# A change to a kernel

A Trainium2 kernel in raw Bass. Each change is traced through the code before it is run; then its result is given, and at the end why.

## The inputs

From the reference program:

~~~python
D_MODEL = 1024
BATCH = 1
SEQ = 256
DEPTH = 2
GRID_W = 64
CTX_LEN = 256
HEAD_DIM = 64
A_HEADS = 8
A_KV_HEADS = 2
A_WINDOW = 128
A_BLOCK = 128
B_HEADS = 8
NA_ROWS = 8
NA_COLS = 16
QA_W = A_HEADS * HEAD_DIM
KVA_W = A_KV_HEADS * HEAD_DIM
QKVB_W = B_HEADS * HEAD_DIM
EVEN_SPLITS = (QA_W, QA_W + KVA_W, QA_W + 2 * KVA_W, QA_W + 2 * KVA_W + QKVB_W, QA_W + 2 * KVA_W + 2 * QKVB_W)
EVEN_IN = QA_W + 2 * KVA_W + 3 * QKVB_W
EVEN_OUT = (A_HEADS + B_HEADS) * HEAD_DIM
C_HEADS = 16
C_Q_RANK = 384
C_KV_RANK = 256
C_NOPE = 64
C_ROPE = 32
C_V = 64
C_IN = C_Q_RANK + C_KV_RANK + C_ROPE
C_OUT = C_HEADS * C_V
Q_BLOCK = 128
D_FF = 4 * D_MODEL
N_EVEN = (DEPTH + 1) // 2
N_ODD = DEPTH // 2
ROPE_THETA = 10000.0
NORM_EPS = 1e-6
NEG_INF = -1e30
DEPTH_2 = 1
EPS = 1e-6
DN_HEADS = 4
DN_DK = 128
DN_DV = 128
DN_KEY = DN_HEADS * DN_DK
DN_VAL = DN_HEADS * DN_DV
DN_CONV = 3
CHUNK = 64
SC_WIDTH = 512
SC_CONV = 3
FN_GROUPS = 4
FN_GROUP_DIM = 128
N_BRANCH = 3
def setup_inputs(seed=0):
    out = dict(first_inputs(seed))
    for name, value in second_inputs(seed + 1).items():
        if name != "x":
            out[name + "_2"] = value
    return out
def setup_inputs(seed=0):
    import zlib
    import numpy as np
    out = dict(_drawn_inputs(seed))
    spreads = {}
    factors = {'norm_mix': 6.616,
     'a_q_norm': 8.0,
     'a_k_norm': 8.0,
     'a_sink': 8.0,
     'b_q_norm': 8.0,
     'b_k_norm': 8.0,
     'b_rpb': 8.0,
     'o_qa_norm': 8.0,
     'o_kva_norm': 6.375,
     'o_qn_nope': 8.0,
     'o_qn_rope': 8.0,
     'o_kn_nope': 8.0,
     'o_kn_rope': 8.0,
     'ctx_2': 52.552,
     'c_ctx_2': 64.0,
     'b_mod_2': 4.518,
     'norm1_g_2': 8.0,
     'dn_a_log_2': 3.57,
     'dn_dt_bias_2': 2.796,
     'dn_onorm_g_2': 200.0,
     'b_gate_2': 22.071,
     'norm2_g_2': 64.0,
     'final_g_2': 28.005,
     'w_fn_out_2': 5.574}
    for name, (base, spread) in spreads.items():
        noise = np.random.default_rng([zlib.crc32(name.encode()), seed]).standard_normal(out[name].shape)
        drawn = base * np.exp(spread * noise) if base else spread * noise
        out[name] = jnp.asarray(drawn.astype(out[name].dtype))
    for name, factor in factors.items():
        out[name] = (out[name] * factor).astype(out[name].dtype)
    return out
~~~

## The kernel

This version passes the check below. Parts that the changes do not touch are left out, as marked.

~~~python
from contextlib import ExitStack
import numpy as np
import concourse.bass as bass
from concourse import mybir
F32 = mybir.dt.float32
F32R = mybir.dt.float32r
ALU = mybir.AluOpType
ACT = mybir.ActivationFunctionType
AX = mybir.AxisListType
P = 128
D = 1024
DC = D // P
LAT = 256
# ... lines 14 to 18 left out
HD = 64
# ... lines 20 to 23 left out
FF = 4096
FF2 = 2816
DN_HEADS = 4
SIDES = 2
# ... lines 28 to 33 stand in the diff
ADA_BANK = 5
SIDE_BANKS = 6
ADA_WIDE = 32
STRIP = 32
def columns(sizes):
    at, out = 0, {}
# ... lines 40 to 47 left out
     ("gain_cq", 3), ("gain_ckv", 2), ("gain_q96", 1), ("gain_kn", 1), ("gain_kr", 1),
     ("conv_qkv", 36), ("conv_sc", 12), ("a_log", 8), ("dt_bias", 8), ("onorm", 1),
     ("b_gate", 24), ("final_g", 8)])
SHARED, N_SHARED = columns([("ident", P), ("ones", P), ("eps", 1), ("fold", ADA_WIDE)])
# ... lines 52 to 58 stand in the diff
    quarter = half // 2
    inv = 10000.0 ** (-np.arange(quarter, dtype=np.float32) / quarter)
    t = np.arange(LAT)
    cos, sin = np.zeros((dims, LAT)), np.zeros((dims, LAT))
# ... lines 63 to 72 left out
def const_arrays():
    i, j = np.arange(P)[:, None], np.arange(P)[None, :]
    shared = np.zeros((P, N_SHARED), np.float32)
    shared[:, SHARED["ident"]] = i == j
    shared[:, SHARED["ones"]] = 1.0
    shared[:, SHARED["eps"]] = EPS
    shared[:, SHARED["fold"]] = np.tile(np.eye(ADA_WIDE), (P // ADA_WIDE, 1))
    c0 = np.zeros((P, N_C0), np.float32)
    strip, spread = np.arange(STRIP)[None, :], (i % STRIP == j // HD).astype(np.float32)
    c0[:, C0["avg"]], c0[:, C0["spread"]] = (i // HD == strip) / HD, spread
    cos, sin, swap = rope_tables(HD)
    c0[:, C0["cos"]], c0[:, C0["sin"]] = np.tile(cos, (2, 1)), np.tile(sin, (2, 1))
    c0[:, C0["rot"]] = np.kron(np.eye(2), swap).T
    scale = HD ** 0.5
    q, k = np.arange(LAT)[:, None], np.arange(LAT)[None, :]
    window = np.where(np.abs(q - k) <= 128, 0.0, MASKED * scale)
    first = np.clip(q % GRID - 8, 0, GRID - 16)
    near = np.where((k % GRID >= first) & (k % GRID < first + 16), 0.0, MASKED * scale)
# ... lines 91 to 93 left out
    c1[:, C1["avg"]], c1[:, C1["spread"]] = (i // HD == strip) / HD, spread
    mean = np.zeros((P, STRIP))
    mean[:64, 0], mean[64:96, 1] = 1 / 64, 1 / 32
    c1[:, C1["avg96"]], c1[:, C1["spread96"]] = mean, spread[:, :MLA_QK]
# ... lines 98 to 102 left out
    rot[64:96, 64:96] = swap.T
    c1[:, C1["rot96"]] = rot
    c2 = np.zeros((P, N_C2), np.float32)
    c2[:, C2["until0"]], c2[:, C2["until1"]] = i <= j, i >= j
# ... lines 107 to 115 stand in the diff
    c2[:, C2["dft_tok"]] = tok.reshape(2, P, 2 * LAT).transpose(1, 0, 2).reshape(P, 4 * LAT)
    ang = 2 * np.pi * ((i * j) % P) / P
    c2[:, C2["dft_cos"]], c2[:, C2["dft_nsin"]] = np.cos(ang) / P ** 0.5, -np.sin(ang) / P ** 0.5
    return {"shared": shared, "c0": c0, "c1": c1, "c2": c2}
# ... lines 120 to 130 left out
def build(nc, dram, out):
    with ExitStack() as ctx:
        def sb(name, *shape):
            return ctx.enter_context(nc.sbuf_tensor(name, [P, *shape], F32))
        sems = {}
        def sem(name):
            if name not in sems:
                sems[name] = ctx.enter_context(nc.semaphore(name))
            return sems[name]
# ... lines 140 to 147 left out
        consts = sb("consts", N_C2)
# ... lines 149 to 161 left out
        ident = shared[:, SHARED["ident"]]
# ... lines 163 to 167 left out
        def k0(name):
            s = C0[name]
            return consts[:, c0_at + s.start:c0_at + s.stop]
        def k1(name):
            s = C1[name]
            return consts[:, c1_at + s.start:c1_at + s.stop]
        def k2(name):
            return consts[:, C2[name]]
        def carve():
            at = [0]
            def take(*shape):
                n = int(np.prod(shape))
# ... lines 180 to 182 left out
                if len(shape) == 1:
                    return a
                if len(shape) == 2:
                    return a.rearrange("p (a b) -> p a b", b=shape[1])
                return a.rearrange("p (a b c) -> p a b c", b=shape[1], c=shape[2])
# ... lines 188 to 195 left out
        probT.append(consts[:, N_C0 + N_C1:N_C0 + N_C1 + TOK])
# ... lines 197 to 209 left out
        def split_tensor(name, *shape, at=None):
            n = int(np.prod(shape))
# ... lines 212 to 215 left out
            t = nc.alloc_sbuf_tensor_at(name, [P, *shape], F32R, offset=slab_at + 4 * at)
            return t[:, :, :] if len(shape) == 2 else t[:, :, :, :]
# ... lines 218 to 238 left out
        tail_lo = [split_tensor(f"{name}_lo", 4, LAT, at=DC * TOK + at)
                   for name, at in zip(TAIL, (8192, 9216, 7168))]
        HIDDEN_CHUNKS = {"mlp0": 8, "mlp1": 16, "ffn": FF2 // P}
        take = carve()
        zs = take(4, LAT)
# ... lines 244 to 250 stand in the diff
        fnT = take(4, LAT)
        scb = take(4, LAT)
        Amat = take(4, 512)
        ktok = take(4, 512)
# ... lines 255 to 260 left out
        beta, gl, G, tG, eG, eGL, eKD, nG, nbeG = (take(4, 8) for _ in range(9))
        dtmp = take(3, 4, 8)
        gsum = take(4, 16)
        work = take(12 * 512)
# ... lines 265 to 271 stand in the diff
        Xb, S, KD, VN = ([work[:, (n + d) * 512:(n + d + 1) * 512] for d in range(2)] for n in (0, 2, 4, 7))
        take = carve()
        take(4, LAT)
# ... lines 275 to 286 left out
        def filled(eng, tag):
            b, _, n = groups[tag]
            eng.wait_ge(psum_filled[b], n + 1)
        def drained(eng, tag):
            b, n, _ = groups[tag]
            eng.wait_ge(psum_drained[b], n + 1)
        def bank(tag):
            return banks[groups[tag][0]]
        def free(tag):
            return psum_drained[groups[tag][0]]
        def columns512(a):
            return a.rearrange("p a b -> p (a b)").rearrange("p (k c) -> p k c", c=512)
        def even_units():
            units = []
            for c in range(8):
                for t in range(4):
                    for hf in range(2):
# ... lines 304 to 309 left out
                        elif a:
# ... lines 311 to 343 left out
        def even_items():
            return [dict(tag=("even", i), rows=slice(0, P), w=TOK, avg=k0("avg"), spread=k0("spread"),
                         squares=prob, raw=qk[:, i, :],
                         outs=[(slice(0, P), par("gain_even")[:, i:i + 1], qk[:, i, :])]) for i in range(13)]
        def q_items():
            return [dict(tag=("uq", i), rows=slice(0, MLA_QK), w=LAT, avg=k1("avg96")[0:MLA_QK, :], spread=k1("spread96"),
# ... lines 350 to 352 left out
        def k_items():
            return [dict(tag=("uk", i), rows=slice(0, P), w=TOK, avg=k1("avg"), spread=k1("spread"),
# ... lines 355 to 371 left out
        NORMS = ["mix0", "mlp0", "mix1", "mlp1", "mix2", "ffn", "final"]
        def squared(name, n):
            return sem("norm_sq"), DC * NORMS.index(name) + n
# ... lines 375 to 380 stand in the diff
        def _(pe):
            mm = nc.tensor.matmul
            def open_group(tag, which=None):
                if which is None:
                    g = opened[0]
                    opened[0] += 1
                    b, n = g % MAIN_BANKS, g // MAIN_BANKS
                else:
                    b = SIDE_BANKS + which % 2
                    n = sum(1 for t in groups.values() if t[0] == b)
                groups[tag] = (b, n, n)
                if which is not None:
                    groups[tag] = (b, n, closed[which % 2])
                if n:
                    pe.wait_ge(psum_drained[b], n)
                return banks[b]
            def keep_busy(b, n):
                for _ in range(n):
                    mm(b[:, 0:LAT], ones, shared[:, 0:LAT], start=True, stop=True)
            def close(ins, tag):
                if groups[tag][0] >= SIDE_BANKS:
                    closed[groups[tag][0] - SIDE_BANKS] += 1
                ins.then_inc(psum_filled[groups[tag][0]], 1)
# ... lines 404 to 412 left out
            def product(tag, kc, lhsT, rhs, rows=slice(0, P), width=TOK, before=None, idle=0):
                b = open_group(tag)
                keep_busy(b, idle)
                for k in range(kc):
                    if before:
                        before(k)
                    last = mm(b[rows, 0:width], lhsT(k), rhs(k), start=k == 0, stop=k == kc - 1)
                close(last, tag)
# ... lines 421 to 443 left out
            def split_linear(name, blocks, hi, lo, width, tag, before=None, lead=False, after=None, idle=(0, 0)):
# ... lines 445 to 644 left out
            split_linear("even_in", range(3), h_high, h_low, TOK, lambda m: ("even", m),
                         lambda k, m: pe.wait_ge(sem("mix0_h"), k + 1) if m == 0 else None, lead=True, after=even_steps,
                         idle=(7, 0))
# ... lines 648 to 794 left out
            def tokens_first(name, src, ready):
                for t in range(4):
                    pe.wait_ge(sem(ready), 4)
# ... lines 798 to 803 left out
            split_linear("in2", [1], tag=lambda m: ("k", m), lead=True, idle=(12, 4),
                         before=lambda k, m: pe.wait_ge(sem("mix2_lo"), k + 1) if m == 0 else None, **mix_part(TOK))
            w = take_block("in2_ba", 0)
            b = open_group(("ba", "strips"))
            for k in range(DC):
                pe.wait_ge(sem("mix2_h"), k + 1)
                strip = slice(k % 4 * STRIP, (k % 4 + 1) * STRIP)
                ins = mm(b[strip, :], w[:, k, :], h[:, k, :], start=k < 4, stop=k >= 4)
            close(ins, ("ba", "strips"))
# ... lines 813 to 817 left out
            tokens_first("vt", vT, "v_silu")
# ... lines 819 to 829 left out
            for i in range(8):
# ... lines 831 to 835 left out
                elif i < 6:
                    branch(7, "fu", i - 4)
            pe.wait_ge(sem("g_ready"), 1)
            for t in range(4):
                b = open_group(("G", t))
                mm(b[:, 0:4], k2("until0"), gl[:, t, 0:4], start=True, stop=True)
                mm(b[:, 4:8], k2("until1"), gl[:, t, 4:8], start=True, stop=True)
                close(mm(b[:, 8:16], ones, gl[:, t, :], start=True, stop=True), ("G", t))
            for g in range(4):
                product(("f1", g), 2, lambda k: fu[:, k, g * P:(g + 1) * P],
                        lambda k: k2("dft_tok")[:, k * 512:(k + 1) * 512],
                        before=(lambda k: drained(pe, ("fu", k))) if g == 0 else None)
            for g in range(4):
                drained(pe, ("f1", g))
                b = open_group(("f2", g))
                mm(b[:, 0:LAT], k2("dft_cos"), fAS[:, g % 2, 0:LAT], start=True, stop=False)
                close(mm(b[:, 0:LAT], k2("dft_nsin"), fAS[:, g % 2, LAT:], start=False, stop=True), ("f2", g))
            pe.wait_ge(sem("q_unit"), 4)
            def heads(tag, lhsT, rhs, which=None, opened=False):
                b = bank(tag) if opened else open_group(tag, which)
                for hd in range(DN_HEADS):
                    ins = mm(b[:, hd * P:(hd + 1) * P], lhsT(hd), rhs(hd), start=True, stop=True)
                close(ins, tag)
            def hs(hd):
                return slice(hd * P, (hd + 1) * P)
            def turned(tag, src, idle=0, ready=None):
                b = open_group(tag)
                keep_busy(b, idle)
                if ready:
                    pe.wait_ge(sem(ready[0]), ready[1])
# ... lines 866 to 886 stand in the diff
                b = open_group(("Gb", d, t))
                close(mm(b[:, :], ones, diagG[:, d, :], start=True, stop=True), ("Gb", d, t))
                branch(*((6, "sx") if n < 4 else (4, "sb")), n % 4)
                if d == 0:
                    heads(("kk", t), lambda hd: kT[:, hd, t * P:(t + 1) * P], lambda hd: kT[:, hd, t * P:(t + 1) * P],
                          which=0)
                    if t < 2:
                        heads(("qk", t), lambda hd: kT[:, hd, t * P:(t + 1) * P],
                              lambda hd: qT[:, hd, t * P:(t + 1) * P], which=1)
                if n == 3:
# ... lines 897 to 905 stand in the diff
                def state_read(tag, d, rows):
                    t = SCAN[d][s]
                    heads((tag, d, s), lambda hd: rows[:, hd, t * P:(t + 1) * P], lambda hd: S[d][:, hs(hd)])
                def new_values(d):
# ... lines 910 to 919 stand in the diff
                        drained(pe, ("S", d, s - 1))
                        state_read("ks", d, kT)
                for d in range(2):
                    if SCAN[d][s] < 2:
                        state_read("o1", d, qT)
                    new_values(d)
                for d in range(2):
                    t = SCAN[d][s]
                    drained(pe, ("vn", d, s))
                    if s < 3:
                        pe.wait_ge(sem("KD_ready"), 2 * s + d + 1)
                        heads(("S", d, s), lambda hd: KD[d][:, hs(hd)], lambda hd: VN[d][:, hs(hd)])
                    if t < 2:
                        heads(("o2", d, s), lambda hd: attnT[:, 2 * d + t, hs(hd)], lambda hd: VN[d][:, hs(hd)])
                if s < 3:
                    ada_block()
            def output_turned():
                for t in range(2):
                    pe.wait_ge(sem("o_ready"), t + 1)
                    b = open_group(("oT", t))
                    for hd in range(DN_HEADS):
                        ins = nc.tensor.transpose(b[:, hs(hd)], otok[:, t, hs(hd)], ident)
                    close(ins, ("oT", t))
# ... lines 943 to 959 left out
            split_linear("ffn_in", range(11), lambda k: h_hi[:, k, 0:LAT], lambda k: h_lo[:, k, 0:LAT], LAT,
                         lambda m: ("ffn_in", m), lambda k, m: pe.wait_ge(sem("ffn_h"), k + 1) if m == 0 else None,
                         lead=True, idle=(8, 2))
# ... lines 963 to 1015 left out
        def _(act):
# ... lines 1017 to 1049 left out
            def ada_copy(batch):
# ... lines 1051 to 1053 left out
                A(ada_row, banks[ADA_BANK][:, :], ACT.Copy).then_inc(sem("ada_copied"), 1)
# ... lines 1055 to 1062 left out
            def item_raw(name, i):
# ... lines 1064 to 1069 left out
                A(it["raw"], bank(it["tag"])[it["rows"], 0:it["w"]], ACT.Copy).then_inc(free(it["tag"]), 1)
# ... lines 1071 to 1085 left out
            def copy_out(tag, dst, width=TOK):
                filled(act, tag)
                A(dst, bank(tag)[:, 0:width], ACT.Copy).then_inc(free(tag), 1)
            split = [0]
            def split_until(end):
                while split[0] < end:
# ... lines 1092 to 1099 left out
                    A(split_part(w_hi, q), raw_part(q), ACT.Copy).then_inc(sem("w_hi_ready"), 1)
# ... lines 1101 to 1107 left out
            def mlp(name, width, func, end):
# ... lines 1109 to 1111 left out
                def high(f):
# ... lines 1113 to 1115 left out
                    A(HID[name][0][:, f % keep, :], relu[name][:, f % 3, 0:width], ACT.Copy).then_inc(sem(f"{name}_hidhi"), 1)
# ... lines 1117 to 1133 left out
            def attention(name):
# ... lines 1135 to 1138 left out
                for i in range(n + lag + 2):
# ... lines 1140 to 1152 left out
                    if lag <= i < n + lag:
# ... lines 1154 to 1159 left out
                        A(a["probT"][j % nprobT][:, 0:w], bank(t)[:, 0:w], ACT.Copy).then_inc(free(t), 1)
                    if name == "even" and n < i <= n + PARTS:
                        split_until(split[0] + 1)
                    if name == "even" and i >= lag + 2 and units[i - lag - 2]["last"]:
                        c = units[i - lag - 2]["c"]
                        act.wait_ge(sem("even_pv"), i - lag - 1)
                        A(h_hi[:, c, :], bank(("even", "o", c))[:, :], ACT.Copy).then_inc(sem("even_ohi"), 1)
# ... lines 1167 to 1231 left out
            act.dma_start(consts[:, 0:N_C2], dram["c2"]).then_inc(sem("c2_in"), 16)
# ... lines 1233 to 1269 left out
            for t in range(4):
                filled(act, ("vt", t))
                A(vtok[t], bank(("vt", t))[:, :].rearrange("p (a b) -> p a b", b=LAT), ACT.Copy).then_inc(free(("vt", t)), 1)
            for i in range(9):
# ... lines 1274 to 1280 left out
                if i:
# ... lines 1282 to 1290 left out
                    elif j < 6:
# ... lines 1292 to 1303 left out
            for t in range(4):
                for d in range(2):
                    n = 2 * t + d
                    act.wait_ge(sem("zA"), n + 1)
                    for hd in range(DN_HEADS):
# ... lines 1309 to 1311 left out
                    if t < 2:
                        act.wait_ge(sem("zB"), n + 1)
                        for hd in range(DN_HEADS):
# ... lines 1315 to 1321 left out
            def decayed_keys(d, s):
                t = SCAN[d][s]
                drained(act, ("kt", t))
                if s:
                    filled(act, ("S", d, s - 1))
                for hd in range(DN_HEADS):
                    ins = A(KD[d][:, hd * P:(hd + 1) * P], ktok[:, t, hd * P:(hd + 1) * P], ACT.Copy,
# ... lines 1329 to 1337 stand in the diff
                    filled(act, ("S", 1, 2))
                    split_until(gate_first + 1)
                for d in range(2):
                    if s:
                        filled(act, ("o2" if SCAN[d][s - 1] < 2 else "S", d, s - 1))
                    else:
                        filled(act, ("tt", STEPS - 1))
# ... lines 1345 to 1348 left out
                if s == 2:
                    act.wait_ge(sem("KD_ready"), 6)
                    for c in range(DC):
                        A(gate_hi[:, c, :], h[:, c, 0:LAT], ACT.Copy).then_inc(sem("gate_in_hi"), 1)
# ... lines 1353 to 1355 left out
            for i in range(24):
# ... lines 1357 to 1373 left out
                if i in (5, 8, 18):
# ... lines 1375 to 1382 left out
                    A(tail_hi[n], (scx, fnT, onT)[n], ACT.Copy).then_inc(sem("tail_hi"), 1)
# ... lines 1384 to 1394 left out
        @block.vector
        def _(dve):
# ... lines 1397 to 1483 left out
            def attention(name):
# ... lines 1485 to 1488 left out
                for i in range(n + lag + 3):
# ... lines 1490 to 1530 left out
                    if name == "even":
                        if n < i <= n + PARTS:
                            split_until(split[0] + 1)
                        if i >= lag + 3 and units[i - lag - 3]["last"]:
                            c = units[i - lag - 3]["c"]
                            dve.wait_ge(sem("even_ohi"), c + 1)
                            V.tensor_tensor(o_lo[:, c, :], bank(("even", "o", c))[:, :], h_hi[:, c, :].bitcast(F32),
                                            ALU.subtract).then_inc(free(("even", "o", c)), 1)
# ... lines 1539 to 1552 left out
            def split_norm(name, width, n, at):
                sides = width // LAT
                for c in range(DC + 1):
# ... lines 1556 to 1565 left out
                    if c:
                        for s in range(sides):
                            cols = slice(s * LAT, (s + 1) * LAT)
                            dve.wait_ge(sem(f"{name}_hi"), (c - 1) * sides + s + 1)
# ... lines 1570 to 1790 left out
            link(V.tensor_tensor(dtmp[:, 0], tG, G, ALU.subtract))
# ... lines 1792 to 1796 left out
            def hs(hd):
                return slice(hd * P, (hd + 1) * P)
            def by_head(a):
                return a.rearrange("p (h c) -> p h c", c=P)
            def spread(m):
                return m.unsqueeze(1).to_broadcast([P, DN_HEADS, P])
            def masked_sums(n):
# ... lines 1804 to 1806 left out
                link(V.tensor_tensor(by_head(zA[:, d, :]), by_head(bank(tg)[:, :]), spread(k2(f"off{d}")), ALU.add))
                V.engine_nop().then_inc(sem("zA"), 1)
                if t < 2:
                    link(V.tensor_tensor(by_head(zB[:, d, :]), by_head(bank(tg)[:, :]), spread(k2(f"offT{d}")),
                                         ALU.subtract))
                    V.engine_nop().then_inc(sem("zB"), 1)
                V.engine_nop().then_inc(free(tg), 1)
            def decayed(n):
# ... lines 1815 to 1818 left out
                dst = Amat[:, t, :] if d == 0 else zC
                for hd in range(DN_HEADS):
                    ins = V.scalar_tensor_tensor(out=dst[:, hs(hd)], in0=bank(tk)[:, hs(hd)],
                                                 scalar=beta[:, t, 4 * d + hd:4 * d + hd + 1], in1=zA[:, d, hs(hd)],
                                                 op0=ALU.mult, op1=ALU.mult)
                link(ins)
                if d:
                    V.engine_nop().then_inc(free(tk), 1)
                    V.tensor_tensor(Amat[:, t, :], Amat[:, t, :], zC, ALU.add).then_inc(sem("A_ready"), 1)
                    dve.wait_ge(sem("A_ready"), t + 1)
# ... lines 1829 to 1834 left out
            for n in range(9):
                if n < 8:
                    masked_sums(n)
                if n:
# ... lines 1839 to 1878 stand in the diff
                dve.wait_ge(sem("gate_in_hi"), c + 1)
                V.tensor_tensor(gate_lo[:, c, :], h[:, c, 0:LAT], gate_hi[:, c, :].bitcast(F32), ALU.subtract)\
                    .then_inc(sem("gate_in"), 1)
            for s in range(4):
                def col(a, d, hd):
                    t = SCAN[d][s]
                    return a[:, t, 4 * d + hd:4 * d + hd + 1]
                if s:
                    for d in range(2):
                        filled(dve, ("ks", d, s))
                        dve.wait_ge(sem("BV_ready"), 2 * (s - 1) + d + 1)
                        for hd in range(DN_HEADS):
                            ins = V.scalar_tensor_tensor(out=Xb[d][:, hs(hd)], in0=bank(("ks", d, s))[:, hs(hd)],
                                                         scalar=col(nbeG, d, hd), in1=Xb[d][:, hs(hd)],
                                                         op0=ALU.mult, op1=ALU.add)
# ... lines 1894 to 1898 left out
                for d in range(2):
                    t = SCAN[d][s]
                    if t < 2:
                        filled(dve, ("o1", d, s))
                        for hd in range(DN_HEADS):
                            ins = V.scalar_tensor_tensor(out=otok[:, t, hs(hd)], in0=bank(("o1", d, s))[:, hs(hd)],
                                                         scalar=col(eG, d, hd), in1=otok[:, t, hs(hd)],
                                                         op0=ALU.mult, op1=ALU.add)
# ... lines 1907 to 1914 left out
                for d in range(2):
                    t = SCAN[d][s]
                    if s < 3:
                        filled(dve, ("S", d, s))
                        for hd in range(DN_HEADS):
                            if s == 0:
                                ins = V.tensor_copy(S[d][:, hs(hd)], bank(("S", d, s))[:, hs(hd)])
                            else:
                                ins = V.scalar_tensor_tensor(out=S[d][:, hs(hd)], in0=S[d][:, hs(hd)],
                                                             scalar=col(eGL, d, hd), in1=bank(("S", d, s))[:, hs(hd)],
                                                             op0=ALU.mult, op1=ALU.add)
                        link(ins)
                        V.engine_nop().then_inc(free(("S", d, s)), 1)
                    if t < 2:
                        filled(dve, ("o2", d, s))
                        link(V.tensor_tensor(otok[:, t, :], otok[:, t, :], bank(("o2", d, s))[:, :], ALU.add))
# ... lines 1931 to 1933 left out
            for i in range(24):
                split_until(PART_END[("gate", i)] + PARTS - 1)
                if i == 3:
                    for t in range(2):
                        filled(dve, ("oT", t))
                        V.tensor_copy(onT[:, :, t * P:(t + 1) * P], by_head(bank(("oT", t))[:, :]))\
# ... lines 1940 to 1955 left out
            for at, name in ((8, "sc_out"), (16, "fn_out"), (0, "dn_out")):
                for c in range(DC):
# ... lines 1958 to 1963 left out
                    if name == "dn_out":
                        drained(dve, t)
                        dve.wait_ge(sem("pair_added"), c + 1)
                        V.tensor_tensor(merged[:, c, :], gates[:, c, :], gates[:, 16 + c, :], ALU.add)\
# ... lines 1968 to 1978 left out
        @block.gpsimd
        def _(pool):
            def rope(name, i):
# ... lines 1982 to 1988 left out
                nc.gpsimd.tensor_tensor(acts[i], acts[i], tmp[rows, i % 2, :], ALU.add)\
                    .then_inc(sem(f"{name}_roped"), 1)
                pool.wait_ge(sem(f"{name}_roped"), i + 1)
            def add_squares(name, cols):
                for c in range(1, DC - 1):
# ... lines 1994 to 1996 left out
                    nc.gpsimd.tensor_tensor(sq_sum[:, cols], sq_sum[:, cols], sq[:, c % 2, cols], ALU.add)\
# ... lines 1998 to 2001 left out
            for j, u in enumerate(ATT["even"]["units"]):
                pr = prob[j % len(prob)][:, 0:u["n"]]
                pool.wait_ge(sem("even_inv"), j + 1)
                nc.gpsimd.tensor_tensor(pr, pr, stat[:, 2, j:j + 1].to_broadcast([P, u["n"]]), ALU.mult)\
# ... lines 2006 to 2014 left out
            for hd in range(MLA_HEADS):
                nc.gpsimd.tensor_copy(k1h[64:96, hd, :], krope[64:96, :]).then_inc(sem("kr_copied"), 1)
            add_squares("mlp1", slice(0, LAT))
# ... lines 2018 to 2025 stand in the diff
                if t:
                    filled(pool, ("Gb", d, t - 1))
                nc.gpsimd.tensor_tensor(by_head(diagG[:, d, :]), ident.unsqueeze(1).to_broadcast([P, DN_HEADS, P]),
                                        G[:, t, 4 * d:4 * d + 4].unsqueeze(2).to_broadcast([P, DN_HEADS, P]),
                                        ALU.mult).then_inc(sem("diag"), 1)
            def scaled_values(dst, d, t, name):
                for a in range(2):
                    ins = nc.gpsimd.tensor_tensor(
                        by_head(dst)[:, 2 * a:2 * a + 2, :], vtok[t][:, a, :].rearrange("p (h c) -> p h c", c=P),
                        beta[:, t, 4 * d + 2 * a:4 * d + 2 * a + 2].unsqueeze(2).to_broadcast([P, 2, P]), ALU.mult)
                ins.then_inc(sem(name), 1)
            filled(pool, ("f1", 3))
            pool.wait_ge(sem("gate_parts"), 3)
# ... lines 2039 to 2055 stand in the diff
                    if s > 1:
# ... lines 2057 to 2067 stand in the diff
                nc.gpsimd.tensor_tensor(gates[:, 16 + c, :], gates[:, 16 + c, :], gates[:, 8 + c, :], ALU.add)\
                    .then_inc(sem("pair_added"), 1)
            add_squares("ffn", slice(0, LAT))
            add_squares("final", slice(0, LAT))
def kernel(**inputs):
# ... lines 2073 to 2075 left out
    def feature_major(t):
        return t.T.reshape(-1, P, t.shape[0]).transpose(1, 0, 2)
# ... lines 2078 to 2082 left out
        return np.repeat(column(v), 2, axis=1)
    def pack(w, cols):
        k, n = w.shape
        return w.reshape(k // P, P, n // cols, cols).transpose(2, 1, 0, 3).reshape(n // cols, P, -1)
    def pack_split(w, cols):
        k, n = w.shape
        return w.reshape(k // P, P, n // cols, cols // P, P).transpose(2, 1, 3, 0, 4).reshape(n // cols, P, -1)
    def sides(u, v):
        return np.stack([column(u), column(v)], axis=2).reshape(P, -1)
# ... lines 2092 to 2094 left out
    w = {
        "ada0": pack(a["ada_w"][0], 512), "ada1": pack(a["ada_w"][1], 512), "ada2": pack(a["w_mod_2"][0], 512),
        "even_in": np.concatenate([pack_split(np.concatenate([e_in[:, 512:640], qa, e_in[:, 768:1664]], 1), 512),
                                   pack(e_in[:, 1792:2304], 512)]),
        "even_in_a": pack_split(np.concatenate([e_in[:, 1664:1792], e_in[:, 640:768]], 1), 256),
        "even_out": pack_split(np.concatenate([a["e_w_out"][0][:512].reshape(8, HD, D)[order].reshape(512, D),
# ... lines 2101 to 2110 left out
    for n in range(2):
        w[f"mlp_up{n}"] = pack_split(a["mlp_w1"][n], 512)
        w[f"mlp_down{n}"] = np.concatenate([pack_split(a["mlp_w2"][n][q * D:(q + 1) * D], 512) for q in range(4)])
    w_in = a["w_in_2"][0]
    w["in2"] = np.concatenate([pack_split(w_in[:, 0:2048], 512), pack(w_in[:, 2064:], 512)])
    w["in2_ba"] = pack(np.pad(w_in[:, 2048:2064], ((0, 0), (0, STRIP - 16))), STRIP)
    p = {
        "cond0": sides(a["c"][0], a["c_ctx"]), "cond2": sides(a["c_2"][0], a["c_ctx_2"]),
        "ada_b0": twice(a["ada_b"][0]), "ada_b1": twice(a["ada_b"][1]), "ada_b2": twice(a["b_mod_2"][0]),
        "norms2": twice(np.concatenate([a["norm1_g_2"][0], a["norm2_g_2"][0]])),
# ... lines 2121 to 2153 left out
~~~

## The check

Each version is built for the chip and then run in the instruction-level simulator with its race detector on. The run must end, and the outputs must be finite and agree with the reference within bounds. A version can fail by a data race, a semaphore race, a deadlock, NaN or inf, wrong values, a read of memory that it has not written, or a refusal by the build. The simulator fills memory that was never written with NaN and refuses most reads of bytes that still belong to an earlier tile.

## Change 1, to the kernel above

~~~diff
--- before.py
+++ after.py
@@ -28,6 +28,7 @@
 EPS = 1e-6
 MASKED = -1e30
 LEVELS = [1, 2, 4, 8, 16, 32, 64]
+HALF = 64
 PART = 8
 PARTS = 3
 MAIN_BANKS = 5
@@ -52,7 +53,8 @@
 C0, N_C0 = columns([("avg", STRIP), ("spread", P), ("rot", P), ("cos", LAT), ("sin", LAT), ("window", 2 * LAT), ("near", 2 * LAT)])
 C1, N_C1 = columns([("avg", STRIP), ("spread", P), ("avg96", STRIP), ("spread96", MLA_QK), ("mean_kr", STRIP), ("rot96", MLA_QK), ("cos96", LAT), ("sin96", LAT)])
 C2, N_C2 = columns([("until0", P), ("until1", P), ("off0", P), ("off1", P), ("offT0", P), ("offT1", P),
-                    ("between", P * len(LEVELS)), ("within", P * len(LEVELS)),
+                    ("between", HALF * len(LEVELS)), ("within", HALF * len(LEVELS)),
+                    ("lower", HALF), ("upper", HALF), ("eye", HALF), ("spare", 11 * HALF),
                     ("dft_tok", 4 * LAT), ("dft_cos", P), ("dft_nsin", P)])
 def rope_tables(dims):
     half = dims // 2
@@ -107,9 +109,13 @@
     c2[:, C2["off0"]], c2[:, C2["off1"]] = np.where(i > j, 0, -MASKED), np.where(i < j, 0, -MASKED)
     c2[:, C2["offT0"]], c2[:, C2["offT1"]] = np.where(j >= i, 0, -MASKED), np.where(j <= i, 0, -MASKED)
     same = [i // s == j // s for s in LEVELS]
-    c2[:, C2["between"]] = np.concatenate([(i // (2 * s) == j // (2 * s)) & ~m for s, m in zip(LEVELS, same)], 1)
-    c2[:, C2["within"]] = np.concatenate([m & np.where(i // s % 2 == 1, j >= i, j <= i)
+    def own_half(m):
+        return np.concatenate([m[:HALF, :HALF], m[HALF:, HALF:]], 0)
+    c2[:, C2["between"]] = np.concatenate([own_half((i // (2 * s) == j // (2 * s)) & ~m)
+                                           for s, m in zip(LEVELS, same)], 1)
+    c2[:, C2["within"]] = np.concatenate([own_half(m & np.where(i // s % 2 == 1, j >= i, j <= i))
                                           for s, m in zip(LEVELS, same)], 1)
+    c2[:, C2["upper"]], c2[:, C2["lower"]], c2[:, C2["eye"]] = own_half(i <= j), own_half(i >= j), own_half(i == j)
     t, u = np.arange(LAT)[:, None], np.arange(LAT)[None, :]
     ang = 2 * np.pi * ((t * u) % LAT) / LAT
     tok = np.concatenate([np.cos(ang), np.sin(ang)], 1) / 16.0
@@ -244,7 +250,8 @@
         kT = take(DN_HEADS, TOK)
         qT = take(DN_HEADS, LAT)
         vT = take(DN_HEADS, TOK)
-        Y = vT
+        Y, YR = (vT.rearrange("p a b -> p (a b)")[:, n * 4 * DN_HEADS * HALF:(n + 1) * 4 * DN_HEADS * HALF]
+                 .rearrange("p (t h c) -> p t h c", h=DN_HEADS, c=HALF) for n in range(2))
         attnT = take(4, 512)
         conv = attnT[:, 0:3, :]
         scx = take(4, LAT)
@@ -265,7 +272,8 @@
         def slots(first, n):
             return work[:, first * 512:(first + n) * 512].rearrange("p (a b) -> p a b", b=512)
         diagG, zA, zB, zC = slots(0, 2), slots(2, 2), slots(4, 2), work[:, 6 * 512:7 * 512]
-        XR, YR, ubuf = slots(0, 4), slots(4, 3), slots(10, 2)
+        XR, ubuf = (work[:, a * 512:b * 512].rearrange("p (t h c) -> p t h c", h=DN_HEADS, c=HALF)
+                    for a, b in ((10, 12), (9, 10)))
         fu, fAS, sc_tmp = slots(7, 2), slots(9, 2), slots(11, 1).rearrange("p a b -> p (a b)").rearrange(
             "p (a b) -> p a b", b=LAT)
         TT = [Amat, X]
@@ -375,6 +383,7 @@
         def summed(name, n):
             return sem("norm_added"), (DC - 2) * NORMS.index(name) + n
         STEPS = 4 * (len(LEVELS) - 1)
+        ENDS = [slice(0, HALF), slice(HALF, P)]
         SCAN = {0: [2, 3, 0, 1], 1: [3, 2, 1, 0]}
         block = ctx.enter_context(nc.Block())
         @block.tensor
@@ -866,21 +875,39 @@
                 for hd in range(DN_HEADS):
                     ins = nc.tensor.transpose(b[:, hs(hd)], src[:, hs(hd)], ident)
                 close(ins, tag)
+            def block(a, t, hd, rows, cols):
+                return a[ENDS[rows], t, hd * P + cols * HALF:hd * P + (cols + 1) * HALF]
+            def half_products(tag, lhsT, rhs, crossed=False, idle=0, ready=None):
+                b = open_group(tag)
+                keep_busy(b, idle)
+                if ready:
+                    pe.wait_ge(sem(ready[0]), ready[1])
+                for hd in range(DN_HEADS):
+                    for e in range(2):
+                        ins = mm(b[ENDS[1 - e if crossed else e], hd * HALF:(hd + 1) * HALF], lhsT(hd, e), rhs(hd, e),
+                                 start=True, stop=True)
+                close(ins, tag)
+            def half_eye(hd, e):
+                return ident[ENDS[e], ENDS[e]]
             def level_step(n):
                 if n < STEPS:
                     t = n % 4
                     pe.wait_ge(sem("YR_ready"), n + 1)
-                    heads(("u", n), lambda hd: Amat[:, t, hs(hd)], lambda hd: YR[:, n % 3, hs(hd)])
+                    if n < STEPS - 4:
+                        half_products(("u", n), lambda hd, e: block(Amat, t, hd, e, e), lambda hd, e: YR[ENDS[e], t, hd, :])
+                    else:
+                        half_products(("u", n), lambda hd, e: block(Amat, t, hd, e, 1 - e),
+                                      lambda hd, e: block(TT[1 - e], t, hd, e, e), crossed=True)
                 if 1 <= n <= STEPS:
                     j = n - 1
                     t = j % 4
                     drained(pe, ("tr", j))
                     drained(pe, ("u", j))
-                    heads(("tt", j), lambda hd: XR[:, t, hs(hd)], lambda hd: ubuf[:, j % 2, hs(hd)])
+                    half_products(("tt", j), lambda hd, e: XR[ENDS[e], t, hd, :], lambda hd, e: ubuf[ENDS[e], j % 2, hd, :])
                 if 2 <= n < STEPS - 2:
                     j = n - 2
                     drained(pe, ("tt", j))
-                    turned(("tr", j + 4), Y[:, j % 4, :])
+                    half_products(("tr", j + 4), lambda hd, e: Y[ENDS[e], j % 4, hd, :], half_eye)
             for n in range(8):
                 t, d = divmod(n, 2)
                 pe.wait_ge(sem("diag"), n + 1)
@@ -897,9 +924,9 @@
                     ada_block()
             tokens_first("kt", kT, "k_unit")
             for t in range(4):
-                turned(("a", t), Amat[:, t, :], 0, ("A_ready", t + 1))
+                half_products(("a", t), lambda hd, e: block(Amat, t, hd, e, e), half_eye, ready=("A_ready", t + 1))
             for t in range(4):
-                turned(("tr", t), Y[:, t, :], 3, ("Y_ready", t + 1))
+                half_products(("tr", t), lambda hd, e: Y[ENDS[e], t, hd, :], half_eye, idle=1, ready=("Y_ready", t + 1))
             for n in range(STEPS + 1):
                 level_step(n)
             for s in range(4):
@@ -910,10 +937,10 @@
                     t = SCAN[d][s]
                     if s:
                         pe.wait_ge(sem("X_ready"), 2 * (s - 1) + d + 1)
-                        pe.wait_ge(sem("TT_rest"), 2 * (s - 1) + d + 1)
                     else:
                         pe.wait_ge(sem("X0_ready"), d + 1)
-                        pe.wait_ge(sem("TT_ready"), d + 1)
+                    pe.wait_ge(sem("TT_diag"), 2 * s + d + 1)
+                    drained(pe, ("tt", STEPS - 4 + t))
                     heads(("vn", d, s), lambda hd: TT[d][:, t, hs(hd)], lambda hd: (Xb if s else VN)[d][:, hs(hd)])
                 if s:
                     for d in range(2):
@@ -1329,9 +1356,13 @@
                             scale=eKD[:, t, 4 * d + hd:4 * d + hd + 1])
                 ins.then_inc(sem("KD_ready"), 1)
             act.wait_ge(sem("G_exp"), 3)
-            filled(act, ("u", STEPS - 1))
             for d in range(2):
                 decayed_keys(d, 0)
+            for n in range(STEPS - 4, STEPS):
+                filled(act, ("u", n))
+                filled(act, ("tt", n - 2))
+                A(ubuf[:, n % 2, :, :], bank(("u", n))[:, 0:LAT].rearrange("p (h c) -> p h c", c=HALF), ACT.Copy)\
+                    .then_inc(free(("u", n)), 1)
             gate_first = parts_before("in2")
             for s in range(4):
                 if s == 3:
@@ -1839,40 +1870,49 @@
                     decayed(n - 1)
                     (short_conv if n < 5 else short_gate)((n - 1) % 4)
             link(V.memset(otok[:, :, :], 0.0))
+            def per_head(m):
+                return m.unsqueeze(1).to_broadcast([P, DN_HEADS, HALF])
+            def halves(tag, rows=slice(0, P)):
+                return bank(tag)[rows, 0:LAT].rearrange("p (h c) -> p h c", c=HALF)
             def level_mask(name, li):
-                return spread(k2(name)[:, li * P:(li + 1) * P])
+                return per_head(k2(name)[:, li * HALF:(li + 1) * HALF])
             filled(dve, ("vt", 3))
             for t in range(4):
                 filled(dve, ("a", t))
-                ins = V.scalar_tensor_tensor(out=by_head(Y[:, t, :]), in0=by_head(bank(("a", t))[:, :]), scalar=-1.0,
+                ins = V.scalar_tensor_tensor(out=Y[:, t, :, :], in0=halves(("a", t)), scalar=-1.0,
                                              in1=level_mask("between", 0), op0=ALU.mult, op1=ALU.mult)
                 ins.then_inc(free(("a", t)), 1)
                 drained(dve, ("a", t))
-                V.tensor_tensor(by_head(Y[:, t, :]), by_head(Y[:, t, :]), spread(ident), ALU.add)\
+                V.tensor_tensor(Y[:, t, :, :], Y[:, t, :, :], per_head(k2("eye")), ALU.add)\
                     .then_inc(sem("Y_ready"), 1)
             def other_root(n):
                 filled(dve, ("tr", n))
-                V.tensor_tensor(by_head(XR[:, n % 4, :]), by_head(bank(("tr", n))[:, :]), level_mask("within", n // 4 + 1),
-                                ALU.mult).then_inc(free(("tr", n)), 1)
+                V.tensor_tensor(XR[:, n % 4, :, :], halves(("tr", n)), level_mask("within", n // 4 + 1), ALU.mult)                    .then_inc(free(("tr", n)), 1)
             filled(dve, ("f2", 3))
             for n in range(4):
                 other_root(n)
+            def final_blocks(t):
+                tag = ("tt", STEPS - 4 + t)
+                filled(dve, tag)
+                V.memset(by_head(TT[0][:, t, :])[ENDS[1], :, 0:HALF], 0.0)
+                for e in range(2):
+                    cols = slice((1 - e) * HALF, (2 - e) * HALF)
+                    ins = V.tensor_scalar(by_head(TT[e][:, t, :])[ENDS[e], :, cols], halves(tag, ENDS[e]), -1.0, None,
+                                          ALU.mult)
+                ins.then_inc(free(tag), 1)
             for n in range(STEPS + 1):
-                if n < STEPS:
+                if n < STEPS - 4:
                     filled(dve, ("u", n))
                     if n >= 2:
                         filled(dve, ("tt", n - 2))
-                    V.tensor_tensor(by_head(ubuf[:, n % 2, :]), by_head(bank(("u", n))[:, :]),
-                                    level_mask("between", n // 4 + 1), ALU.mult).then_inc(free(("u", n)), 1)
-                if n:
+                    V.tensor_tensor(ubuf[:, n % 2, :, :], halves(("u", n)), level_mask("between", n // 4 + 1), ALU.mult)\
+                        .then_inc(free(("u", n)), 1)
+                if n > STEPS - 4:
+                    final_blocks((n - 1) % 4)
+                elif n:
                     filled(dve, ("tt", n - 1))
-                    V.tensor_tensor(Y[:, (n - 1) % 4, :], Y[:, (n - 1) % 4, :], bank(("tt", n - 1))[:, :], ALU.subtract)\
+                    V.tensor_tensor(Y[:, (n - 1) % 4, :, :], Y[:, (n - 1) % 4, :, :], halves(("tt", n - 1)), ALU.subtract)\
                         .then_inc(free(("tt", n - 1)), 1)
-                    t, d = (n - 1) % 4, (n - 1) % 4 - 2
-                    if n > STEPS - 4 and d >= 0:
-                        drained(dve, ("tt", n - 1))
-                        V.tensor_tensor(by_head(TT[d][:, t, :]), by_head(Y[:, t, :]), spread(k2(f"until{d}")), ALU.mult)\
-                            .then_inc(sem("TT_ready"), 1)
                 if 2 <= n < STEPS - 2:
                     other_root(n + 2)
             def rest_of_gate(c):
@@ -2018,8 +2058,8 @@
             add_squares("mix2", slice(0, TOK))
             def by_head(a):
                 return a.rearrange("p (h c) -> p h c", c=P)
-            def spread(name, li):
-                return k2(name)[:, li * P:(li + 1) * P].unsqueeze(1).to_broadcast([P, DN_HEADS, P])
+            def per_head(m, rows=slice(0, P)):
+                return m[rows, :].unsqueeze(1).to_broadcast([m[rows, :].shape[0], DN_HEADS, HALF])
             pool.wait_ge(sem("G_parts"), 1)
             for n in range(8):
                 t, d = divmod(n, 2)
@@ -2039,17 +2079,35 @@
             for d in range(2):
                 drained(pool, ("vt", SCAN[d][0]))
                 scaled_values(VN[d], d, SCAN[d][0], "X0_ready")
+            nc.gpsimd.memset(by_head(TT[1].rearrange("p t c -> p (t c)"))[:, :, HALF:P], 0.0)
+            settled_count = [0]
+            def settled(ins):
+                settled_count[0] += 1
+                ins.then_inc(sem("pool_settled"), 1)
+                pool.wait_ge(sem("pool_settled"), settled_count[0])
+            def kept(d, t, e):
+                return nc.gpsimd.tensor_tensor(by_head(TT[d][:, t, :])[ENDS[e], :, e * HALF:(e + 1) * HALF],
+                                               Y[ENDS[e], t, :, :], per_head(k2("lower" if d else "upper"), ENDS[e]), ALU.mult)
             for n in range(STEPS):
                 li, t = n // 4 + 1, n % 4
                 if li == 1:
                     pool.wait_ge(sem("Y_ready"), t + 1)
                 else:
                     drained(pool, ("tt", n - 4))
-                if n >= 3:
-                    filled(pool, ("u", n - 3))
-                nc.gpsimd.tensor_tensor(by_head(YR[:, n % 3, :]), by_head(Y[:, t, :]), spread("within", li), ALU.mult)\
-                    .then_inc(sem("YR_ready"), 1)
-            filled(pool, ("tt", STEPS - 3))
+                if n < STEPS - 4:
+                    nc.gpsimd.tensor_tensor(YR[:, t, :, :], Y[:, t, :, :],
+                                            per_head(k2("within")[:, li * HALF:(li + 1) * HALF]), ALU.mult)\
+                        .then_inc(sem("YR_ready"), 1)
+                else:
+                    pool.wait_ge(sem("YR_ready"), n)
+                    settled(kept(1, t, 0))
+                    kept(0, t, 1).then_inc(sem("YR_ready"), 1)
+            def other_side(d, s):
+                kept(d, SCAN[d][s], d).then_inc(sem("TT_diag"), 1)
+                pool.wait_ge(sem("TT_diag"), 2 * s + d + 1)
+            pool.wait_ge(sem("YR_ready"), STEPS)
+            for d in range(2):
+                other_side(d, 0)
             for s in range(1, 4):
                 for d in range(2):
                     drained(pool, ("vt", SCAN[d][s]))
@@ -2057,11 +2115,9 @@
                         filled(pool, ("vn", d, s - 1))
                     scaled_values(Xb[d], d, SCAN[d][s], "BV_ready")
                 for d in range(2):
-                    t = SCAN[d][s]
-                    drained(pool, ("tt", STEPS - 4 + t))
-                    nc.gpsimd.tensor_tensor(by_head(TT[d][:, t, :]), by_head(Y[:, t, :]),
-                                            k2(f"until{d}").unsqueeze(1).to_broadcast([P, DN_HEADS, P]), ALU.mult)\
-                        .then_inc(sem("TT_rest"), 1)
+                    if not d:
+                        pool.wait_ge(sem("BV_ready"), 2 * s)
+                    other_side(d, s)
             for c in range(DC):
                 drained(pool, ("sc_out", c))
                 drained(pool, ("fn_out", c))
~~~

### Trace

1. The diff, hunk by hunk.
- `HALF = 64`; `C2` shrinks `between`/`within` to 64 columns per level and adds `lower`, `upper`, `eye`, `spare`; masks go through `own_half`.
- `Y`, `YR`: the two 1024-column halves of `vT`. `XR`: work slots 10-11. `ubuf`: slot 9.
- `ENDS` names partitions 0-63 and 64-127.
- PE: `block`, `half_products`, `half_eye` serve groups `u`, `tt`, `tr`, `a`; `vn` waits on `TT_diag` and drained `tt`.
- ACT: `filled(act, ("u", STEPS - 1))` removed; it now drains `u` 20-23 into `ubuf`.
- DVE: half-width ops; `final_blocks` writes `TT`; `TT_ready` gone.
- Pool: memset of `TT[1]`, `kept`, `other_side`, semaphores `pool_settled`, `TT_diag`; `TT_rest` gone.

2. Sizes. Old `C2` part: 2 × 128 × 7 = 1792 columns. New: 2 × 448 + 3 × 64 + 704 = 1792, so `N_C2` is unchanged. `vT` is 4 × 512 = 2048 columns, split into 1024 + 1024 = 4 × 4 × 64 each. `XR` has t = 4, `ubuf` t = 2. STEPS = 24. All views fit.

3. `half_products`, uncrossed. For each hd: e = 0 has `lhsT` and `rhs` on partitions 0-63 and writes `b[0:64, hd*64:(hd+1)*64]`; e = 1 uses partitions 64-127 and writes `b[64:128, ...]`. The Trainium skill, "TensorE: Matmul & The Clock Gate", takes the tile's row from the operands' start partition and its column from the output's start partition, so these are tiles (0,0) and (64,64), both legal positions. In the crossed case `block(Amat, t, hd, e, 1 - e)` and `block(TT[1 - e], t, hd, e, e)` both start on `ENDS[e]`, and the output is on `ENDS[1 - e]`: tiles (0,64) and (64,0), also matching.

4. Do the two row tiles collide in the bank? Both write one bank back to back with no semaphore. The Trainium skill, "PSUM — Partial Sum Buffer", quotes AWS that different row tiles cannot access one bank at once, and measured the error for one bank × quadrant. Here e = 0 always writes quadrants 0-1 and e = 1 quadrants 2-3 within one group (swapped when crossed), so no quadrant is shared by the two row tiles. The quote is per bank, the measurement per quadrant: a risk remains if the check goes by bank. Across groups, `open_group` waits on `psum_drained[b]`, which follows the earlier group's completion. Inside `tr` 0-3, `keep_busy(b, 1)` writes all 128 partitions from a full tile, then the wait on `Y_ready`, then 64-row tiles on the same quadrants; that is a different tiling mode, which the measurement does not cover.

5. Written bits. Every matmul has `start=True, stop=True`, so nothing accumulates; cleared bits leave the data. Readers take `bank(tag)[rows, 0:LAT]`, 256 columns, all written on all 128 partitions.

6. `Y`/`YR` over `vT`. DVE waits `filled(dve, ("vt", 3))` before writing `Y`. Pool writes `YR` after `Y_ready`, which follows that wait. The removed `filled(pool, ("u", n - 3))`: `YR[t]` at step n was read by `u` n-4; pool waits drained `tt` n-4, and `tt` n-4 waits `drained(pe, ("u", j))`. At n = 4: `tt` 0 drained implies `u` 0 done. Closed. `Y[t]` update by DVE at step n follows `tt` n-1, behind `u` n-1, behind `YR_ready`, and `drained(pe, ("tr", j))` covers the `tr` read.

7. `XR` and `ubuf` over `fAS` (slots 9-10) and `sc_tmp` (slot 11). `filled(dve, ("f2", 3))` precedes `other_root`, covering `fAS`. `sc_tmp`'s user `short_conv` is left out; old `ubuf` already lay on slots 10-11, written behind `u` 0. `XR[n % 4]` rewritten by `other_root(n + 2)` (`tr` n+2 overwrites the slot read by `tt` n-2): `tr` j+4 waits drained `tt` j. Last: n = 21 gives `tr` 23.

8. Removed ACT wait. `KD` is slots 4-5 (n = 4, d = 0, 1), which held old `YR`; the wait guarded that. `YR` has moved. Slots 4-5 are also `zB`; `decayed_keys` waits `drained(act, ("kt", t))`, and the last `zB` readers are in left-out lines. `kt` is issued after all eight `Gb` groups. The `attnT` product reading `zB` is unseen.

9. ACT drains of `u` 20-23. n = 20: waits `u` 20 and `tt` 18, the last reader of `ubuf[0]`; DVE's write at n = 18 precedes `tt` 18. n = 23 waits `tt` 21, which needs `u` 21 drained, done earlier in ACT order. DVE no longer frees these, so each is freed once. Drain counts on one bank stay ordered through `open_group`. No cycle.

10. Pool writes to `TT`. Memset of `TT[1]` columns 64-127 per head: `TT[1]` is `X`, whose allocation is left out; it follows `gate_parts`, drained `vt` waits. It is ordered before `kept` by later `YR_ready` self-waits: at n = 20 `pool.wait_ge(sem("YR_ready"), 20)`. `kept(1, t, 0)` writes X rows 0-63, columns 0-63; `kept(0, t, 1)` writes `Amat` rows 64-127, columns 64-127. The last reader of that diagonal block is `u` 16+t, done since pool drained `tt` 16+t. `u` 20+t reads only off-diagonal `Amat` blocks. `YR_ready` totals 24.

11. `final_blocks(t)`, n = 21..24, t = 0..3. After `tt` 20+t, hence after `u` 20+t drained, DVE zeroes `Amat` rows 64-127 columns 0-63 and writes rows 0-63 columns 64-127: disjoint. It writes X rows 64-127 columns 0-63. The memset has no increment of its own; the increment sits on the last `tensor_scalar` in DVE's FIFO. `other_side` adds `Amat` (0,0) and X (1,1), the latter over the memset. All four blocks of each `TT[d]` are written before `vn`, with `TT_diag` at 2s+d+1 up to 8 and drained `tt` 20+t. `Y` is no longer updated after `tt` 19, and pool drained 16-19.

12. Values. With M = A as stored, level step: u = Aᵀ·YR, tt = XRᵀ·u, Y -= tt, per 64-block as before. Last level s = 64, old `within`: rows 0-63 lower triangle, rows 64-127 upper. `kept(1, t, 0)` uses `lower` on rows 0-63, `kept(0, t, 1)` `upper` on rows 64-127: same. Crossed e = 0: output rows 64-127 = A01ᵀ·YR0, the old block u(1,0). `tt` e = 1 gives XR1ᵀ·u(1,0) = block (1,0), negated into `TT[1]` (`until1`, lower). e = 0 gives block (0,1) into `TT[0]`, upper. `tr` as a matmul with `half_eye` equals the transpose. Masks match `until0`/`until1`.

13. DVE operands: at most one PSUM input; two SBUF inputs start at partition 0. Pool's `kept` inputs both start at `ENDS[e]`, and each Q7 core stays on its partitions.

14. Weighing. No certain fault appears. Possible ones, in order: a bank-level objection to the two row tiles (step 4), a race on `zB` after the removed wait, same-engine ordering of increment-free memsets. The riskiest new access is the paired write in `half_products`, closed by `b[ENDS[1 - e if crossed else e], ...]` keeping quadrants apart. The forecast is a pass.

Verdict before the run: it passes the check (chance of passing: 62 in 100).

### Result

The version passed the check. It also gave the right result on a Trainium2 chip.

## Why change 1 passed

A near version failed with a data race:

~~~text
PsumBankConflict: PSUM bank conflict (core 0): PE WRITE(bank2) and the earlier PE WRITE(bank2) both use PSUM bank 2, partitions 0-31, and nothing orders them: the earlier instruction is PE instruction #5754 and engine PE is only synchronized with PE instructions through #5737. PSUM collision: two Tensor Engine matmuls from different row tiles (stationary operands at SBUF partitions 0 and 64, tiling mode 64x64) write the same PSUM bank quadrant (partitions 0-63 and 0-63) without ordering. The PE array runs different row tiles of one tiling mode concurrently; on trn2 this is NRT error 1004 (PSUM_COLLISION) at 4 or more fp32 columns per matmul and silently wrong sums at 1-2 columns.
[cut]
~~~

From that version to this one (the hunks that bear on the fault; 6 others are left out):

~~~diff
--- before.py
+++ after.py
@@ -878,26 +878,16 @@
             def block(a, t, hd, rows, cols):
                 return a[ENDS[rows], t, hd * P + cols * HALF:hd * P + (cols + 1) * HALF]
-            def half_products(tag, lhsT, rhs, place, ready=None):
-                b = open_group(tag)
-                if ready:
-                    pe.wait_ge(*ready)
-                for hd in range(0, DN_HEADS, 2):
-                    for g, e in ((hd, 0), (hd + 1, 1), (hd, 1), (hd + 1, 0)):
-                        rows, at = place(g, e)
-                        ins = mm(b[ENDS[rows], at * HALF:(at + 1) * HALF], lhsT(g, e), rhs(g, e), start=True, stop=True)
-                close(ins, tag)
-            def by_block(hd, e):
-                return e, hd
-            def by_pair(hd, e):
-                return hd % 2, hd // 2 * 2 + e
-            def pairs_turned(tag, t, idle=0, ready=None):
+            def half_products(tag, lhsT, rhs, crossed=False, idle=0, ready=None):
                 b = open_group(tag)
                 keep_busy(b, idle)
                 if ready:
                     pe.wait_ge(sem(ready[0]), ready[1])
-                for g in range(2):
-                    ins = nc.tensor.transpose(b[:, g * P:(g + 1) * P],
-                                              Y[:, t, 2 * g:2 * g + 2, :].rearrange("p h c -> p (h c)"), ident)
+                for hd in range(DN_HEADS):
+                    for e in range(2):
+                        ins = mm(b[ENDS[1 - e if crossed else e], hd * HALF:(hd + 1) * HALF], lhsT(hd, e), rhs(hd, e),
+                                 start=True, stop=True)
                 close(ins, tag)
+            def half_eye(hd, e):
+                return ident[ENDS[e], ENDS[e]]
             def level_step(n):
                 if n < STEPS:
@@ -905,9 +895,8 @@
                     pe.wait_ge(sem("YR_ready"), n + 1)
                     if n < STEPS - 4:
-                        half_products(("u", n), lambda hd, e: block(Amat, t, hd, e, e), lambda hd, e: YR[ENDS[e], t, hd, :],
-                                      by_pair)
+                        half_products(("u", n), lambda hd, e: block(Amat, t, hd, e, e), lambda hd, e: YR[ENDS[e], t, hd, :])
                     else:
                         half_products(("u", n), lambda hd, e: block(Amat, t, hd, e, 1 - e),
-                                      lambda hd, e: block(TT[1 - e], t, hd, e, e), lambda hd, e: by_pair(hd, 1 - e))
+                                      lambda hd, e: block(TT[1 - e], t, hd, e, e), crossed=True)
                 if 1 <= n <= STEPS:
                     j = n - 1
@@ -915,10 +904,9 @@
                     drained(pe, ("tr", j))
                     drained(pe, ("u", j))
-                    half_products(("tt", j), lambda hd, e: XR[ENDS[hd % 2], t, hd // 2 * 2 + e, :],
-                                  lambda hd, e: ubuf[ENDS[hd % 2], j % 2, hd // 2 * 2 + e, :], by_block)
+                    half_products(("tt", j), lambda hd, e: XR[ENDS[e], t, hd, :], lambda hd, e: ubuf[ENDS[e], j % 2, hd, :])
                 if 2 <= n < STEPS - 2:
                     j = n - 2
                     drained(pe, ("tt", j))
-                    pairs_turned(("tr", j + 4), j % 4)
+                    half_products(("tr", j + 4), lambda hd, e: Y[ENDS[e], j % 4, hd, :], half_eye)
             for n in range(8):
                 t, d = divmod(n, 2)
~~~

The weakest place is `half_products`: eight matmuls write one bank with no semaphore between them, alternating operands on `ENDS[0]` and `ENDS[1]`, which are two row tiles.

The deciding rule comes from the message and from the Trainium skill, "PSUM — Partial Sum Buffer": different row tiles of one tiling mode must not write the same bank × quadrant unordered. That page also quotes AWS more broadly, per bank; the message checks per quadrant.

The line that holds it is `b[ENDS[1 - e if crossed else e], hd * HALF:(hd + 1) * HALF]`. The output half depends on `e` alone, as does the operands' start partition, so within a group each row tile owns two quadrants.

The near version placed outputs with `by_pair`, `return hd % 2, hd // 2 * 2 + e`. In its `u` groups the operands start on `ENDS[e]`, but head 0 goes to partitions 0-63 for both `e`: "stationary operands at SBUF partitions 0 and 64", "partitions 0-63 and 0-63". Its `tt` groups mix likewise, with operands on `ENDS[hd % 2]` and `by_block` outputs. The message names no group; the pair is likely `(0, 0)` and `(0, 1)` of an early `u` group. Disjoint columns give no protection, and at 64 columns the message gives error 1004 (near version on a chip: not run).

The trace in hindsight. Step 4 decided it, by the real cause. Its doubt "if the check goes by bank" is settled: the message speaks of the bank quadrant, and the version passed.

Step 10 holds in "ordered before `kept` by later `YR_ready` self-waits": the loop holds 4 such waits, n = 20 to 23, the first just before the first `kept`, and the memset carries no increment. The ordering rests on the completion of later Pool instructions over all 128 partitions.

Step 10 is false in "`u` 20+t reads only off-diagonal `Amat` blocks": for e = 1 the moving operand `block(TT[1 - e], t, hd, e, e)` is the `Amat` block on rows 64-127, columns 64-127, which `kept(0, t, 1)` has just written. The PE wait on `YR_ready` orders that read.

Step 13 is false in "each Q7 core stays on its partitions": the cores are counted from the operand's start partition, so a `kept` on `ENDS[1]` runs on other cores than a 128-partition Pool instruction uses for partitions 64-127. The Pool waits on `YR_ready`, `pool_settled`, `TT_diag` and `BV_ready` keep those instructions apart.

Steps 7, 8 and 10 rested on left-out lines: `sc_tmp` users, `zB` readers, the allocation of `X`. The race detector raised none of these, nor the `keep_busy` doubt or the increment-free memsets. One right chip result does not exclude a timing-dependent fault.

To carry over. When matmuls are split into 64-row tiles that share one PSUM bank with no wait between them, list for each matmul the operands' start partition and the output quadrants, and check that no quadrant is written from two row tiles; disjoint columns do not separate them.
